# SBUF layout of the FFN stream operands: spacing inside the token and hidden-state regions, with the weight area and everything above it up to `small_at` moved up by 512 bytes

A Trainium2 kernel in raw Bass, reviewed for correctness before it was run.

## The reference

~~~python
import jax, jax.numpy as jnp
from jax import lax
import numpy as np
D_MODEL = 1024
BATCH = 1
SEQ = 512
DEPTH = 1
CHUNK = 64
Q_BLOCK = 128
SB_HEADS = 8
SB_HEAD_DIM = 64
SB_WIDTH = SB_HEADS * SB_HEAD_DIM
RET_HEADS = 4
RET_KEY_DIM = 128
RET_VALUE_DIM = 128
RET_QK_WIDTH = RET_HEADS * RET_KEY_DIM
RET_V_WIDTH = RET_HEADS * RET_VALUE_DIM
D_FF = 4 * D_MODEL
RMS_EPS = 1e-6
GN_EPS = 1e-5
ROPE_BASE = 10000.0
SPLIT_SIZES = (SB_WIDTH, SB_WIDTH, SB_WIDTH,
               RET_QK_WIDTH, RET_QK_WIDTH, RET_V_WIDTH, RET_V_WIDTH,
               D_MODEL, D_MODEL)
SPLIT_POINTS = tuple(int(p) for p in np.cumsum(SPLIT_SIZES)[:-1])
W_IN_COLS = int(sum(SPLIT_SIZES))
kernel_name = "sandwich_macaron_stickbreak_retention_hybrid"
def rms_norm(x, g):
    xf = x.astype(jnp.float32)
    y = xf * lax.rsqrt(jnp.mean(xf * xf, axis=-1, keepdims=True) + RMS_EPS)
    return (y * g.astype(jnp.float32)).astype(x.dtype)
def swiglu(h, w_gate, w_up, w_down):
    return (jax.nn.silu(h @ w_gate) * (h @ w_up)) @ w_down
def rotary(x, pos):
    half = x.shape[-1] // 2
    inv_freq = ROPE_BASE ** (-jnp.arange(half, dtype=jnp.float32) / half)
    ang = pos[:, None] * inv_freq[None, :]
    cos = jnp.cos(ang)[None, :, None, :]
    sin = jnp.sin(ang)[None, :, None, :]
    x1, x2 = x[..., :half], x[..., half:]
    return jnp.concatenate([x1 * cos - x2 * sin, x1 * sin + x2 * cos], axis=-1)
def stick_breaking_attention(q, k, v):
    seq = q.shape[1]
    scale = q.shape[-1] ** -0.5
    outs = []
    for i in range(seq // Q_BLOCK):
        start, end = i * Q_BLOCK, (i + 1) * Q_BLOCK
        qb = q[:, start:end]
        kb = k[:, :end]
        vb = v[:, :end]
        z = jnp.einsum('bqhd,bkhd->bhqk', qb, kb) * scale
        t_pos = start + jnp.arange(Q_BLOCK)
        s_pos = jnp.arange(end)
        causal = s_pos[None, :] < t_pos[:, None]
        log_keep = jnp.where(causal, jax.nn.log_sigmoid(-z), 0.0)
        suffix = lax.cumsum(log_keep, axis=3, reverse=True)
        between = jnp.concatenate(
            [suffix[..., 1:], jnp.zeros_like(suffix[..., :1])], axis=-1)
        w = jnp.where(causal, jnp.exp(jax.nn.log_sigmoid(z) + between), 0.0)
        outs.append(jnp.einsum('bhqk,bkhd->bqhd', w, vb))
    return jnp.concatenate(outs, axis=1)
def retention_chunkwise(q, k, v, log_gamma):
    b, seq, h, dk = q.shape
    dv = v.shape[-1]
    n = seq // CHUNK
    qc = q.reshape(b, n, CHUNK, h, dk)
    kc = k.reshape(b, n, CHUNK, h, dk)
    vc = v.reshape(b, n, CHUNK, h, dv)
    idx = jnp.arange(CHUNK, dtype=jnp.float32)
    diff = idx[:, None] - idx[None, :]
    inner_decay = jnp.where(diff[None] >= 0,
                            jnp.exp(jnp.maximum(diff, 0.0)[None] * log_gamma[:, None, None]),
                            0.0)
    scores = jnp.einsum('bnchd,bnmhd->bnhcm', qc, kc) * inner_decay
    inner = jnp.einsum('bnhcm,bnmhe->bnche', scores, vc)
    k_decay = jnp.exp((CHUNK - 1 - idx)[:, None] * log_gamma[None, :])
    chunk_kv = jnp.einsum('bnmhd,bnmhe->nbhde', kc * k_decay[None, None, :, :, None], vc)
    chunk_decay = jnp.exp(CHUNK * log_gamma)[None, :, None, None]
    def step(state, kv):
        return chunk_decay * state + kv, state
    _, prev_states = lax.scan(step, jnp.zeros((b, h, dk, dv), jnp.float32), chunk_kv)
    q_decay = jnp.exp((idx + 1.0)[:, None] * log_gamma[None, :])
    cross = jnp.einsum('bnchd,nbhde->bnche', qc * q_decay[None, None, :, :, None], prev_states)
    return (inner + cross).reshape(b, seq, h, dv)
def head_group_norm(o):
    mu = jnp.mean(o, axis=-1, keepdims=True)
    var = jnp.mean(jnp.square(o - mu), axis=-1, keepdims=True)
    return (o - mu) * lax.rsqrt(var + GN_EPS)
def setup_inputs(seed: int = 0) -> dict:
    key = jax.random.key(seed)
    ks = jax.random.split(key, 20)
    def dense(k, fan_in, fan_out):
        return jax.random.normal(k, (DEPTH, fan_in, fan_out), jnp.float32) * fan_in ** -0.5
    def gain(k):
        return 1.0 + 0.02 * jax.random.normal(k, (DEPTH, D_MODEL), jnp.float32)
    return {
        "x": jax.random.normal(ks[0], (BATCH, SEQ, D_MODEL), jnp.float32),
        "g_ffn1_pre": gain(ks[1]),
        "g_ffn1_post": gain(ks[2]),
        "w_ffn1_gate": dense(ks[3], D_MODEL, D_FF),
        "w_ffn1_up": dense(ks[4], D_MODEL, D_FF),
        "w_ffn1_down": dense(ks[5], D_FF, D_MODEL),
        "g_mix_pre": gain(ks[6]),
        "w_in": dense(ks[7], D_MODEL, W_IN_COLS),
        "w_proj_sb": dense(ks[8], SB_WIDTH, D_MODEL),
        "w_proj_ret": dense(ks[9], RET_V_WIDTH, D_MODEL),
        "w_out": dense(ks[10], D_MODEL, D_MODEL),
        "g_mix_post": gain(ks[11]),
        "g_ffn2_pre": gain(ks[12]),
        "g_ffn2_post": gain(ks[13]),
        "w_ffn2_gate": dense(ks[14], D_MODEL, D_FF),
        "w_ffn2_up": dense(ks[15], D_MODEL, D_FF),
        "w_ffn2_down": dense(ks[16], D_FF, D_MODEL),
    }
def reference(x, g_ffn1_pre, g_ffn1_post, w_ffn1_gate, w_ffn1_up, w_ffn1_down,
              g_mix_pre, w_in, w_proj_sb, w_proj_ret, w_out, g_mix_post,
              g_ffn2_pre, g_ffn2_post, w_ffn2_gate, w_ffn2_up, w_ffn2_down):
    b, seq, _ = x.shape
    f32 = jnp.float32
    pos = jnp.arange(seq, dtype=f32)
    log_gamma = jnp.log(1.0 - 2.0 ** (-5.0 - jnp.arange(RET_HEADS, dtype=f32)))
    for l in range(DEPTH):
        h = rms_norm(x, g_ffn1_pre[l])
        x = x + 0.5 * rms_norm(swiglu(h, w_ffn1_gate[l], w_ffn1_up[l], w_ffn1_down[l]),
                               g_ffn1_post[l])
        h = rms_norm(x, g_mix_pre[l])
        proj = h @ w_in[l]
        (q_sb, k_sb, v_sb, q_r, k_r, v_r, g_r,
         gate_sb, gate_ret) = jnp.split(proj, SPLIT_POINTS, axis=-1)
        shp_sb = (b, seq, SB_HEADS, SB_HEAD_DIM)
        o_sb = stick_breaking_attention(q_sb.reshape(shp_sb).astype(f32),
                                        k_sb.reshape(shp_sb).astype(f32),
                                        v_sb.reshape(shp_sb).astype(f32))
        o_sb = o_sb.reshape(b, seq, SB_WIDTH).astype(x.dtype)
        shp_qk = (b, seq, RET_HEADS, RET_KEY_DIM)
        qr = rotary(q_r.reshape(shp_qk).astype(f32), pos)
        kr = rotary(k_r.reshape(shp_qk).astype(f32), pos) * RET_KEY_DIM ** -0.5
        vr = v_r.reshape(b, seq, RET_HEADS, RET_VALUE_DIM).astype(f32)
        o_r = head_group_norm(retention_chunkwise(qr, kr, vr, log_gamma))
        o_r = (o_r.reshape(b, seq, RET_V_WIDTH) * jax.nn.silu(g_r.astype(f32))).astype(x.dtype)
        merged = (jax.nn.sigmoid(gate_sb) * (o_sb @ w_proj_sb[l])
                  + jax.nn.sigmoid(gate_ret) * (o_r @ w_proj_ret[l]))
        x = x + rms_norm(merged @ w_out[l], g_mix_post[l])
        h = rms_norm(x, g_ffn2_pre[l])
        x = x + 0.5 * rms_norm(swiglu(h, w_ffn2_gate[l], w_ffn2_up[l], w_ffn2_down[l]),
                               g_ffn2_post[l])
    return x
_drawn_inputs = setup_inputs
def setup_inputs(seed=0):
    import zlib
    import numpy as np
    out = dict(_drawn_inputs(seed))
    spreads = {}
    factors = {'g_ffn1_pre': 2.904,
     'g_ffn1_post': 4.391,
     'g_mix_post': 11.022,
     'g_ffn2_pre': 19.849,
     'g_ffn2_post': 33.831}
    for name, (base, spread) in spreads.items():
        noise = np.random.default_rng([zlib.crc32(name.encode()), seed]).standard_normal(out[name].shape)
        drawn = base * np.exp(spread * noise) if base else spread * noise
        out[name] = __import__('jax').numpy.asarray(drawn.astype(out[name].dtype))
    for name, factor in factors.items():
        out[name] = (out[name] * factor).astype(out[name].dtype)
    return out
~~~

## The kernel before

This version passed the check below.

Parts that the change does not touch are left out, as marked.

~~~python
from contextlib import ExitStack
import numpy as np
import concourse.bass as bass
from concourse import mybir
ALU = mybir.AluOpType
ACT = mybir.ActivationFunctionType
F32 = mybir.dt.float32
F32R = mybir.dt.float32r
P = 128
T = 512
D = 1024
KD = D // P
TT = T // P
FF = 4096
NF = FF // P
SBH, SBD = 8, 64
RH, RD = 4, 128
PAIRS = SBH * SBD // P
RMS_EPS, GN_EPS = 1e-6, 1e-5
ARENA = 212832
UNIT = KD * P
SLOTS = 4
AHEAD = 2
HALF = T // 2
KH = KD // 2
PRODUCTS = 7
NG = NF // 2
PE_ORDER = (1, 2, 6, 7, 5, 4, 3)
SPLIT_ORDER = (1, 2, 7, 6, 5, 4, 3)
DOWN_ORDER = (1, 7, 6, 4, 5, 2, 3)
DOWN_UNITS = 8
CHUNKS = 4
LEFT = 3
PLACE = {7: 0, 5: 1, 4: 2, 3: 3, 1: 4, 2: 5, 6: 6}
RAW11, RAW21, RAW12, RAW22 = range(4)
FIRST_SPLITS = ((RAW11, 0, UNIT), (RAW21, 0, UNIT // 2), (RAW21, UNIT // 2, UNIT // 2), (RAW12, 0, UNIT // 2),
                (RAW12, UNIT // 2, UNIT // 2), (RAW22, 0, UNIT // 2), (RAW22, UNIT // 2, UNIT // 2))
FIRST_FREE = {1: 5, 2: 5, 6: 6}
def made(p, m):
    return p * PRODUCTS + PE_ORDER.index(m) + 1
def splits(p, m):
    return p * PRODUCTS + SPLIT_ORDER.index(m) + 1
U_UP1 = 0
U_DOWN1 = U_UP1 + PRODUCTS * NG
U_V = U_DOWN1 + PRODUCTS * DOWN_UNITS
U_HEADS = U_V + 8
U_MERGE = U_HEADS + 5 * PAIRS
U_OUT = U_MERGE + 4 * KD
U_UP2 = U_OUT + KD
U_DOWN2 = U_UP2 + PRODUCTS * NG
U_END = U_DOWN2 + PRODUCTS * DOWN_UNITS
def raw_turn(u):
    return (u // SLOTS - (PRODUCTS - SLOTS) * NG // SLOTS * ((u >= U_DOWN1) + (u >= U_DOWN2))
            - 9 * ((u >= U_V) + (u >= U_END)))
C_QSB, C_KSB, C_VSB, C_QR, C_KR, C_VR, C_GR, C_GATE_SB, C_GATE_RET = 0, 4, 8, 12, 16, 20, 24, 28, 36
IDENT, EPS, MEAN, NEG_TRI, NEG_ONES = 0, 128, 130, 258, 386
CONST_COLS = 514
CONST_BYTES = 2080
LINE = 2048
def constants():
    p = np.arange(P)
    c = np.zeros((P, CONST_COLS), np.float32)
    c[:, IDENT:IDENT + P] = np.eye(P)
    c[:, MEAN:MEAN + P] = 1.0 / RD
    c[:, NEG_TRI:NEG_TRI + P] = np.where(p[:, None] >= p[None, :], -1.0, 0.0)
    c[:, NEG_ONES:NEG_ONES + P] = -1.0
    c[:, EPS] = RMS_EPS
    c[:, EPS + 1] = GN_EPS
    log_gamma = np.log(1.0 - 2.0 ** (-5.0 - np.arange(RH)))
    lag = np.arange(T)[None, :] - p[:, None]
    decay = np.where(lag[:, None] >= 0, np.exp(np.maximum(lag, 0)[:, None] * log_gamma[None, :, None]), 0.0)
    decay = (decay * RD ** -0.5).astype(np.float32)
    half = RD // 2
    inv = (np.float32(10000.0) ** (-np.arange(half, dtype=np.float32) / np.float32(half))).astype(np.float32)
    ang = (np.arange(T, dtype=np.float32)[None, :] * inv[:, None]).astype(np.float32)
    cos, sin = np.cos(ang.astype(np.float64)), np.sin(ang.astype(np.float64))
    rope = np.stack([np.concatenate([cos, cos]), np.concatenate([sin, -sin])], 1).astype(np.float32)
    return c, decay, rope
FILLS = [("q", 0), ("k", 0)]
for _p in range(PAIRS):
    FILLS += [("qr", _p), ("kr", _p)] + ([("q", _p + 1), ("k", _p + 1)] if _p + 1 < PAIRS else []) + [("g", _p)]
FILL_COL = {"q": C_QSB, "k": C_KSB, "qr": C_QR, "kr": C_KR, "g": C_GR}
SHARE = (15, 13, 11, 9, 6)
def schedule_heads():
    steps = []
    for p in range(PAIRS):
        steps += [[(p, 0, b), (p, 1, b)] for b in reversed(range(TT))]
        steps += [[(p, 2, b), (p, 2, b - 1)] for b in range(TT - 1, 0, -2)]
    fill = [("mm", f, k) for f in range(len(FILLS)) for k in range(KD)]
    fill += [("gate", j, k) for j in range(2) for k in range(KD)]
    per_pair = 12
    gn_at = {3: "a", 5: "d", 7: "e", 8: "g", 9: "f"}
    groups = []
    for n in range(per_pair * PAIRS + 12):
        step, half = n // 2, n % 2
        group = []
        if half == 0:
            if 1 <= step <= len(steps) and steps[step - 1][0][1] < 2:
                group += [("s", tile) for tile in steps[step - 1]]
            if step < len(steps):
                group += [("z", tile) for tile in steps[step]]
            if 2 <= step < len(steps) + 2:
                group += [("o", tile) for tile in steps[step - 2]]
        elif step < len(steps) and steps[step][0][1] < 2:
            group += [("split", tile) for tile in steps[step]]
        p, r = n // per_pair, n % per_pair
        if r == 11 and p < PAIRS:
            group.append(("sb_out", p))
        if p >= 1 and r in gn_at:
            group.append(("gn_" + gn_at[r], p - 1))
        groups.append(group)
    share = [SHARE[b] for b in reversed(range(TT))] + [SHARE[TT]] * (len(steps) // PAIRS - TT)
    dealt = [0]
    for n in range(len(groups)):
        dealt.append(dealt[-1] + share[n // 2 % len(share)])
    lead, last = 2 * KD + 4, per_pair * PAIRS - 6
    need = (len(FILLS) - 1) * KD
    events, at = fill[:lead], lead
    for n, group in enumerate(groups):
        events += group
        if n < last:
            upto = lead + (need - lead) * dealt[n + 1] // dealt[last]
        elif n < last + 2:
            upto = need + KD // 2 * (n + 1 - last)
        else:
            upto = need + KD + (len(fill) - need - KD) * (n - 1 - last) // (len(groups) - last - 2)
        events += fill[at:upto]
        at = upto
    return events
def chain_first(events):
    ordered, held = [], []
    split_ahead = False
    for ev in events:
        if ev[0] == "z" and ev[1][1] < 2:
            split_ahead = True
        if split_ahead and ev[0] in ("mm", "gate"):
            held.append(ev)
            continue
        ordered.append(ev)
        if ev[0] == "split" and ev[1][1] == 1:
            ordered += held
            held, split_ahead = [], False
    return ordered
def build(nc, x, gains, w_gate1, w_up1, w_down1, w_in, w_proj_sb, w_proj_ret, w_out,
          w_gate2, w_up2, w_down2, const, decay_t, rope_t, x_mid, out):
    with ExitStack() as ctx:
        base = -(-nc.sbuf_base // 32) * 32
        ctx.enter_context(nc.sbuf_tensor("arena", [P, ARENA // 4], F32))
        top = [0]
        def place(name, shape, dt=F32, at=None):
            size = -(-int(np.prod(shape[1:])) * 4 // 32) * 32
            off = top[0] if at is None else at
            if at is None:
                top[0] += size
            assert off + size <= ARENA, (name, off + size)
            return nc.alloc_sbuf_tensor_at(name, shape, dt, offset=base + off), off + size
        small_at = ARENA - 5 * 32 - 8 * P - CONST_BYTES
        cst, e = place("cst", [P, CONST_COLS], at=small_at)
        ssq, e = place("ssq", [P, 2 * TT], at=e)
        std, e = place("std", [P, 2 * TT], at=e)
        rstd, e = place("rstd", [P, 2 * TT], at=e)
        v_sum, e = place("v_sum", [P, TT, RH], at=e)
        tri, e = place("tri", [P, 2 * P], F32R, at=e)
        x_tok, _ = place("x_tok", [P, TT, D])
        h_at = top[0]
        h_hi, _ = place("h_hi", [P, KD, T], F32R)
        h_lo, _ = place("h_lo", [P, KD, T], F32R)
        w_raw, _ = place("w_raw", [P, SLOTS, UNIT])
        w_hi, w_lo, w_sum = [], [], []
        for i in range(PRODUCTS):
            if i == SLOTS:
                mix_at = top[0]
            w_hi.append(place(f"w_hi{i}", [P, UNIT], F32R)[0])
            w_sum.append(place(f"w_sum{i}", [P, UNIT], at=top[0])[0])
            w_lo.append(place(f"w_lo{i}", [P, UNIT], F32R)[0])
        act_at = top[0]
        assert act_at % LINE == 0
        act, ea = place("act", [P, 2, 2, NG, HALF], at=act_at)
        a22_hi, e = place("a22_hi", [P, KH, HALF], F32R, at=0)
        a22_lo, e = place("a22_lo", [P, KH, HALF], F32R, at=e)
        s4_hi, e = place("s4_hi", [P, KH, HALF], F32R, at=e)
        s4, _ = place("s4", [P, KH, HALF], at=e)
        s4_lo, e = place("s4_lo", [P, KH, HALF], F32R, at=e)
        assert e == h_at
        a1_hi, e = place("a1_hi", [P, KD, HALF], F32R, at=h_at)
        a1_lo, e = place("a1_lo", [P, KD, HALF], F32R, at=e)
        s1_hi, e = place("s1_hi", [P, KH, HALF], F32R, at=e)
        s1, _ = place("s1", [P, KH, HALF], at=e)
        s1_lo, e = place("s1_lo", [P, KH, HALF], F32R, at=e)
        s2_hi, e = place("s2_hi", [P, KH, HALF], F32R, at=e)
        s2, _ = place("s2", [P, KH, HALF], at=e)
        s2_lo, e = place("s2_lo", [P, KH, HALF], F32R, at=e)
        s3_hi, e = place("s3_hi", [P, KH, HALF], F32R, at=ea)
        s3, _ = place("s3", [P, KH, HALF], at=e)
        s3_lo, e = place("s3_lo", [P, KH, HALF], F32R, at=e)
        a1, e1 = place("a1", [P, KD, HALF], at=e)
        m7_c, _ = place("m7_c", [P, T], at=e)
        m1_c, e = place("m1_c", [P, T], at=e1)
        u2_c, e = place("u2_c", [P, T], at=e)
        assert e <= small_at
        d_sum, e = place("d_sum", [P, DOWN_UNITS, UNIT], at=h_at)
        d_m1_raw = [place(f"d_m1_raw{i}", [P, UNIT], at=at)[0] for i, at in
                    enumerate((ea + 3 * UNIT * 4, ea, ea + UNIT * 4, 0))]
        d_t1 = [place(f"d_t1_{q}", [P, UNIT], at=at)[0] for q, at in
                ((4, ea + 3 * UNIT * 4), (5, 2 * UNIT * 4), (6, 3 * UNIT * 4), (7, ea + 4 * UNIT * 4))]
        l_hi, l_lo, e = [], [], mix_at
        for i in range(LEFT):
            l_hi.append(place(f"l_hi{i}", [P, CHUNKS, HALF], F32R, at=e)[0])
            l_lo.append(place(f"l_lo{i}", [P, CHUNKS, HALF], F32R, at=e + UNIT * 4)[0])
            e += 2 * UNIT * 4
        assert e <= act_at
        d_m1, e = place("d_m1", [P, 2, T], at=ea)
        d_m7, e = place("d_m7", [P, 2, T], at=e)
        d_u2, e = place("d_u2", [P, 2, T], at=e)
        xn_m, e = place("xn_m", [P, 2, D], at=e)
        assert e <= small_at
        g_m, e = place("g_m", [P, 2, D], at=act_at + 2 * NG * HALF * 4)
        junk_m, e = place("junk_m", [P, D], at=e)
        quarter = NG * HALF * 4
        g_f, e = place("g_f", [P, 2, D], at=act_at + 4096)
        b22_hi, e = place("b22_hi", [P, UNIT], F32R, at=e)
        a21_hi, e = place("a21_hi", [P, KH, HALF], F32R, at=act_at + quarter + 4096)
        b22_lo, e = place("b22_lo", [P, UNIT], F32R, at=act_at + quarter + 12288)
        a21_lo, e = place("a21_lo", [P, KH, HALF], F32R, at=act_at + 2 * quarter + 4096)
        xn_f, e = place("xn_f", [P, 2, D], at=act_at + 3 * quarter + 4096)
        junk_f, e = place("junk_f", [P, D], at=e)
        assert e <= ea
        decay, e = place("decay", [P, RH, T], at=mix_at)
        rope, e = place("rope", [P, 2, T], at=e)
        region = e
        assert region % LINE == 0
        en = region + 6 * D * 4
        sp_hi, e2 = place("sp_hi", [P, 2, T], F32R, at=0)
        sp_lo, e2 = place("sp_lo", [P, 2, T], F32R, at=e2)
        gn_c, e2 = place("gn_c", [P, T], at=e2)
        cum_hi, e2 = place("cum_hi", [P, 2, 2, T - P], F32R, at=e2)
        assert e2 <= TT * D * 4
        sp, e3 = place("sp", [P, 2, T], at=region)
        wt, e3 = place("wt", [P, 4, T], at=e3)
        gn_t, e3 = place("gn_t", [P, T], at=e3)
        cum_lo, e3 = place("cum_lo", [P, 2, 2, T - P], F32R, at=e3)
        cum, e3 = place("cum", [P, 2, T - P], at=e3)
        assert e3 <= en
        v_sb, e3 = place("v_sb", [P, TT, T], at=en)
        v_r, e3 = place("v_r", [P, TT, T], at=e3)
        qk_hi, e3 = place("qk_hi", [P, 2, 2, T], F32R, at=e3)
        qk_lo, e3 = place("qk_lo", [P, 2, 2, T], F32R, at=e3)
        qk_r, e3 = place("qk_r", [P, 2, T], at=e3)
        g_r, e3 = place("g_r", [P, T], at=e3)
        proj_t, e3 = place("proj_t", [P, T], at=e3)
        oe = (small_at - 4 * PAIRS * T * 4) // LINE * LINE
        assert e3 <= oe, (e3, oe)
        o_sb_hi, e4 = place("o_sb_hi", [P, PAIRS, T], F32R, at=oe)
        o_sb_lo, e4 = place("o_sb_lo", [P, PAIRS, T], F32R, at=e4)
        o_r_hi, e4 = place("o_r_hi", [P, RH, T], F32R, at=e4)
        gn_l, _ = place("gn_l", [P, RH, T], at=e4)
        o_r_lo, e4 = place("o_r_lo", [P, RH, T], F32R, at=e4)
        sig, e6 = place("sig", [P, 4, T], at=region)
        tm, e6 = place("tm", [P, 2, 2, T], at=e6)
        assert e6 <= en
        m_hi, e5 = place("m_hi", [P, KD, T], F32R, at=en)
        m_lo, e5 = place("m_lo", [P, KD, T], F32R, at=e5)
        assert e5 <= oe, (e5, oe)
        ps = ctx.enter_context(nc.psum_tensor("ps", [P, 8, T], F32))
        def sem(name):
            return ctx.enter_context(nc.semaphore(name))
        raw_full = [sem(f"raw_full{i}") for i in range(SLOTS)]
        w_hi_done, w_lo_done, unit_done = sem("w_hi_done"), sem("w_lo_done"), sem("unit_done")
        ident_in, const_in, tables_in = sem("ident_in"), sem("const_in"), sem("tables_in")
        x_in = [sem(f"x_in{t}") for t in range(TT)]
        g_in = [sem(f"g_in{i}") for i in range(6)]
        y_ready, y_squared, y_std, y_rstd, y_scaled, x_done = (
            sem("y_ready"), sem("y_squared"), sem("y_std"), sem("y_rstd"), sem("y_scaled"), sem("x_done"))
        x_squared, x_std, x_rstd, xn_done, xt_done, h_hi_done, h_lo_done = (
            sem("x_squared"), sem("x_std"), sem("x_rstd"), sem("xn_done"), sem("xt_done"), sem("h_hi_done"),
            sem("h_lo_done"))
        silu_done, a_done = sem("silu_done"), sem("a_done")
        f_sum, l_hi_done, l_lo_done = sem("f_sum"), sem("l_hi_done"), sem("l_lo_done")
        r_load = [sem(f"r_load{q}") for q in range(DOWN_UNITS)]
        r_full = [sem(f"r_full{q}") for q in range(DOWN_UNITS)]
        y_squared_first, y_first = sem("y_squared_first"), sem("y_first")
        m1_in = [sem(f"m1_in{i}") for i in range(SLOTS)]
        t1_made = sem("t1_made")
        r_neg, d_copied, d_summed, y_half, m1_added = (
            sem("r_neg"), sem("d_copied"), sem("d_summed"), sem("y_half"), sem("m1_added"))
        xn_first, xt_first, hi_first, lo_first, w_head_hi, w_head_lo = (
            sem("xn_first"), sem("xt_first"), sem("hi_first"), sem("lo_first"), sem("w_head_hi"), sem("w_head_lo"))
        a1_kept, comb_done, s_hi_done, s_lo_done = sem("a1_kept"), sem("comb_done"), sem("s_hi_done"), sem("s_lo_done")
        t_done, copied, summed = sem("t_done"), sem("copied"), sem("summed")
        x_left = [sem("x_left0"), sem("x_left1")]
        v_ready, v_copied = sem("v_ready"), sem("v_copied")
        q_hi_done, q_lo_done, rope_mul, rope_done, g_copied = (
            sem("q_hi_done"), sem("q_lo_done"), sem("rope_mul"), sem("rope_done"), sem("g_copied"))
        z_ready, l_step, sp_raw, sp_ready, cum_done, s_done = (
            sem("z_ready"), sem("l_step"), sem("sp_raw"), sem("sp_ready"), sem("cum_done"), sem("s_done"))
        w_raw_done, w_masked, w_ret, o_done = sem("w_raw_done"), sem("w_masked"), sem("w_ret"), sem("o_done")
        osb_hi_done, osb_lo_done = sem("osb_hi_done"), sem("osb_lo_done")
        v_summed, v_centred = sem("v_summed"), sem("v_centred")
        x_spilled, x_early, x_back, tri_done = sem("x_spilled"), sem("x_early"), sem("x_back"), sem("tri_done")
        sp_hi_done, sp_lo_done, cum_hi_done, cum_lo_done = (
            sem("sp_hi_done"), sem("sp_lo_done"), sem("cum_hi_done"), sem("cum_lo_done"))
        gn_copied, gn_squared, gn_var, gn_std = (
            sem("gn_copied"), sem("gn_squared"), sem("gn_var"), sem("gn_std"))
        gate_abs, gate_exp, gate_ln, gate_log, gate_scaled, gate_made = (
            sem("gate_abs"), sem("gate_exp"), sem("gate_ln"), sem("gate_log"), sem("gate_scaled"), sem("gate_made"))
        gn_v, or_hi_done, or_lo_done = sem("gn_v"), sem("or_hi_done"), sem("or_lo_done")
        sig_done, tm_done, m_done, m_hi_done, m_lo_done = (
            sem("sig_done"), sem("tm_done"), sem("m_done"), sem("m_hi_done"), sem("m_lo_done"))
        out_stored = sem("out_stored")
        def wait(eng, s, value):
            if isinstance(value, int) and value <= 0:
                return
            eng.wait_ge(s, value)
        def cum_count(i):
            return 6 * (i // 8) + min(i % 8 + 1, 6) if i >= 0 else 0
        def c(col, n=P):
            return cst[:, col:col + n]
        events = schedule_heads()
        score_tiles = [e[1] for e in events if e[0] == "z"]
        sb_tiles = [t for t in score_tiles if t[1] < 2]
        ret_tiles = [t for t in score_tiles if t[1] == 2]
        o_tiles = [e[1] for e in events if e[0] == "o"]
        s_tiles = [e[1] for e in events if e[0] == "s"]
        assert o_tiles == score_tiles and s_tiles == sb_tiles
        O_SB, O_RET, FILL = 4, 5, 6
        GATE_BANK = (6, 7)
        G_PRE1, G_POST1, G_PRE_MIX, G_POST_MIX, G_PRE2, G_POST2 = range(6)
        G_TILE = (g_f[:, 0, :], g_m[:, 0, :], g_m[:, 1, :], g_f[:, 0, :], g_f[:, 1, :], g_m[:, 0, :])
        XN, JUNK = (xn_f, xn_m, xn_f), (junk_f, junk_m, junk_f)
        B_UP, B_M2, B_DOWN = (0, 1), 2, 3
        B_GATE, B_FIRST_UP = ((4, 1), (0, 1)), (2, 3)
        LAST = SLOTS
        def merge_bank(par, j):
            return ((6, 7, 0, 1), (2, 3, 4, 5))[par][j]
        def v_slot(j):
            return j + 1 if j in (4, 5) else j % SLOTS
        def half_units(stage_unit):
            return UNIT // 2 if stage_unit % 4 >= 2 else UNIT
        def unit_cols(u):
            return half_units(u - U_MERGE) if U_MERGE <= u < U_OUT else UNIT
        def bank_pair(t):
            return ps[:, 2 * t:2 * t + 2, :]
        def tok(t):
            return slice(t * P, (t + 1) * P)
        def tile_bank(n, t, dh):
            return (6 + dh, 5 * dh)[t - 2] if n == 0 and t >= 2 else 2 * t + dh
        def block_of(n, t, dh):
            return ps[:, tile_bank(n, t, dh), :].rearrange("p (k c) -> p k c", c=P)
        def channels_of(half):
            return slice(half * KH, (half + 1) * KH)
        def pair_cols(tile):
            return tile[:, :].rearrange("p (f t) -> p f t", f=2)
        def bank_cols(bank):
            return ps[:, bank, :].rearrange("p (f t) -> p f t", f=2)
        def left_of(m, c):
            j, half = {1: (0, 1), 7: (0, 0), 6: (0, 0), 4: (1, 0), 5: (0, 1), 2: (1, 1), 3: (0, 0)}[m]
            return act[:, j, half, c * CHUNKS:(c + 1) * CHUNKS, :]
        SUM_AT = (0, 2, 3, 5, 6, 7, 8, 9, 12, 13, 14, 15, 18, 19, 20, 21)
        T1_AT = {1: (2, 3), 2: (4,), 3: (5,), 4: (6, 7)}
        def t1_at(q):
            return w_raw[:, q, :] if q < SLOTS else d_t1[q - SLOTS][:, :]
        def b11_at(q):
            return w_raw[:, q, :] if q < SLOTS else d_m1_raw[q - SLOTS][:, :]
        def down_banks(m):
            return {1: (4, 6), 2: (4, 6), 6: (5, 7), 5: (5, 7), 3: (5, 7), 7: (0, 2), 4: (0, 2)}[m]
        def bank_two(first):
            return ps[:, first:first + 3:2, :]
        N_T = 4 * (NG - 1)
        T_ORDER = (7, 6, 4, 5)
        N_SUMS = 3 * (NG - 1)
        FIRST_AT = {RAW11: (w_hi[PLACE[1]], w_lo[PLACE[1]]), RAW21: (w_hi[PLACE[2]], w_lo[PLACE[2]]),
                    RAW12: (w_hi[PLACE[6]], w_lo[PLACE[6]]), RAW22: (b22_hi, b22_lo)}
        block = ctx.enter_context(nc.Block())
        @block.sync
        def _(sp_eng):
            def load(u, slot, src, cols=UNIT):
                sp_eng.wait_ge(w_lo_done, u - (SLOTS - 1))
                dst = w_raw[:, slot, 0:cols].rearrange("p (k c) -> p k c", k=src.shape[1])
                sp_eng.dma_start(dst, src).then_inc(raw_full[slot], 16)
            def cols(w, f):
                return w.rearrange("(k p) c -> p k c", p=P)[:, :, bass.ts(f, P)]
            def rows(w, f):
                return w[bass.ts(f, P), :].rearrange("p (k c) -> p k c", k=KD)
            def gain(i):
                sp_eng.dma_start(G_TILE[i], gains[i].unsqueeze(0).broadcast_to([P, D])).then_inc(g_in[i], 16)
            def ffn_loads(fi, u0, wg, wu, wd, x_src):
                ud = u0 + PRODUCTS * NG
                def block(slot, p):
                    w = wg if slot in (RAW11, RAW21) else wu
                    d0 = 0 if slot in (RAW11, RAW12) else KH
                    return w.rearrange("(k p) c -> p k c", p=P)[:, d0:d0 + KH, bass.ts(p, 2 * P)]
                def fetch(slot, src, used=None):
                    if used is not None:
                        sp_eng.wait_ge(*used)
                    dst = w_raw[:, slot, :].rearrange("p (k c) -> p k c", k=src.shape[1])
                    sp_eng.dma_start(dst, src).then_inc(raw_full[slot], 16)
                def pair(p):
                    fetch(RAW11, block(RAW11, p), (t_done, p * 4 + (fi * N_T - 4)))
                    fetch(RAW12, block(RAW12, p))
                    fetch(RAW21, block(RAW21, p))
                    fetch(RAW22, block(RAW22, p), (w_lo_done, p * PRODUCTS + u0))
                for slot in range(SLOTS):
                    wait(sp_eng, w_lo_done, u0 - SLOTS + slot + 1)
                    fetch(slot, block(slot, 0))
                    if fi == 0 and slot < 2:
                        first_tile(2 + slot)
                if fi:
                    for t in range(TT):
                        sp_eng.wait_ge(x_done, TT + t + 1)
                        sp_eng.dma_start(x_mid[tok(t), :], x_tok[:, t, :]).then_inc(x_left[t // 2], 16)
                for slot, parts in ((RAW11, 1), (RAW21, 3), (RAW12, 5), (RAW22, 7)):
                    fetch(slot, block(slot, 1), (w_lo_done, u0 + parts))
                with sp_eng.Fori(2, NG) as p:
                    pair(p)
                def down_block(m, q):
                    j, d = m
                    return wd.rearrange("(g j p) c -> p g j c", j=2, p=P)[:, 2 * q:2 * q + 2, j, d * T:(d + 1) * T]
                def sum_load(m, q):
                    dst = d_sum[:, q, :].rearrange("p (g c) -> p g c", g=2)
                    sp_eng.dma_start(dst, down_block(m, q)).then_inc(r_load[q], 16)
                sp_eng.wait_ge(t_done, (fi + 1) * N_T)
                def m1_load(i):
                    dst = d_m1_raw[i][:, :].rearrange("p (g c) -> p g c", g=2)
                    sp_eng.dma_start(dst, down_block((0, 0), SLOTS + i)).then_inc(m1_in[i], 16)
                fetch(RAW11, down_block((0, 0), RAW11))
                fetch(RAW21, down_block((0, 0), RAW21))
                sp_eng.wait_ge(comb_done, 8 * fi + 8)
                m1_load(0)
                sp_eng.wait_ge(unit_done, ud - PRODUCTS + PE_ORDER.index(2) + 1)
                for q in range(4):
                    sum_load((0, 1), q)
                fetch(RAW12, down_block((0, 0), RAW12))
                fetch(RAW22, down_block((0, 0), RAW22), (w_lo_done, ud))
                sp_eng.wait_ge(unit_done, ud - PRODUCTS + PE_ORDER.index(7) + 1)
                m1_load(1)
                m1_load(2)
# ... lines 437 to 492 left out
            sp_eng.wait_ge(s_done, len(sb_tiles))
            sp_eng.wait_ge(gn_v, 2 * PAIRS)
            for t in range(TT):
                sp_eng.dma_start(x_tok[:, t, :], x_mid[tok(t), :]).then_inc(x_back, 16)
# ... lines 497 to 512 left out
        def _(pe):
# ... lines 514 to 543 left out
            def transposed(n, t):
                pe.wait_ge(xn_done, TT * n + t + 1)
                for k in range(KD):
                    mm = pe.transpose(ps[:, tile_bank(n, t, k // KH), tok(k % KH)], XN[n][:, t % 2, k * P:(k + 1) * P],
                                      c(IDENT))
                mm.then_inc(xt_done, 1)
# ... lines 550 to 552 left out
            def transposed_half(t, half):
                pe.wait_ge(xn_done if half else xn_first, t + 1)
                for k in range(KH):
                    mm = pe.transpose(ps[:, 2 * t + half, tok(k)], XN[0][:, t, (half * KH + k) * P:(half * KH + k + 1) * P],
                                      c(IDENT))
                mm.then_inc(xt_done if half else xt_first, 1)
            def first_gate_head():
                pe.wait_ge(lo_first, 2)
                wh, wl = FIRST_AT[RAW11]
                for part in range(2):
# ... lines 563 to 566 left out
                    for f in range(2):
                        o = ps[:, B_GATE[0][0], f * HALF:(f + 1) * HALF]
                        for k in (2 * part, 2 * part + 1):
                            cols = slice((2 * k + f) * P, (2 * k + f + 1) * P)
# ... lines 571 to 576 left out
            def blocks(bank, weights, hi, lo, first, last):
                for f in range(2):
                    o = ps[:, bank, f * HALF:(f + 1) * HALF]
                    for k in range(KH):
                        col = (2 * k + f) * P
                        wh, wl = weights[0][:, col:col + P], weights[1][:, col:col + P]
                        pe.matmul(o, wh, hi[:, k, :], start=first and f == 0 and k == 0, stop=False,
                                  skip_group_check=True)
                        pe.matmul(o, wh, lo[:, k, :], start=False, stop=False, skip_group_check=True)
                        mm = pe.matmul(o, wl, hi[:, k, :], start=False, stop=last and k == KH - 1,
                                       skip_group_check=True)
                return mm
            A11, A12 = (a1_hi[:, 0:KH], a1_lo[:, 0:KH]), (a1_hi[:, KH:KD], a1_lo[:, KH:KD])
            A21, A22 = (a21_hi, a21_lo), (a22_hi, a22_lo)
            def product_of(m, bank):
                stream = {1: A11, 2: A12, 3: (s4_hi, s4_lo), 4: A22, 5: (s1_hi, s1_lo), 6: (s2_hi, s2_lo),
                          7: (s3_hi, s3_lo)}[m]
                blocks(bank, (w_hi[PLACE[m]], w_lo[PLACE[m]]), *stream, m in (1, 2, 7), m in (2, 3, 4)
# ... lines 595 to 771 left out
            for ev in events:
# ... lines 773 to 787 left out
                elif ev[0] == "z":
                    p, hh, b = ev[1]
                    W = T - b * P
# ... lines 791 to 812 left out
                elif ev[0] == "s":
                    p, hh, b = ev[1]
                    W = T - b * P
# ... lines 816 to 831 left out
                elif ev[0] == "o":
                    p, hh, b = ev[1]
                    W = T - b * P
# ... lines 835 to 857 left out
                elif ev[0] == "gn_d":
                    pe.wait_ge(gn_copied, ev[1] + 1)
                    pe.wait_ge(gn_squared, ev[1] + 1)
                    pe.matmul(ps[:, O_RET, :], c(MEAN), gn_t[:, :], start=True, stop=True).then_inc(gn_var, 1)
            pe.wait_ge(osb_lo_done, PAIRS)
            def merge(d, par, waits, first=0):
                for j, (hi, lo, nk) in enumerate(((h_hi, h_lo, KD), (h_hi, h_lo, KD),
                                                  (o_sb_hi, o_sb_lo, PAIRS), (o_r_hi, o_r_lo, RH))):
                    if j < first:
                        continue
# ... lines 868 to 925 left out
        def _(act_eng):
# ... lines 927 to 972 left out
            def stream_hi(n, t):
                act_eng.wait_ge(xt_done, TT * n + t + 1)
                if n == 1 or t < 2:
                    o = h_hi if n == 1 else a1_hi
                    act_eng.activation(o[:, :, tok(t)], bank_pair(t).rearrange("p b (k c) -> p (b k) c", c=P), ACT.Copy
                                       ).then_inc(h_hi_done, 1)
                else:
# ... lines 980 to 982 left out
                    act_eng.activation(a21_hi[:, :, tok(t - 2)], block_of(n, t, 0), ACT.Copy)
                    act_eng.activation(a22_hi[:, :, tok(t - 2)], block_of(n, t, 1), ACT.Copy).then_inc(h_hi_done, 1)
            def stream_hi_half(t, half):
                act_eng.wait_ge(xt_done if half else xt_first, t + 1)
                act_eng.activation(a1_hi[:, channels_of(half), tok(t)], block_of(0, t, half), ACT.Copy
                                   ).then_inc(h_hi_done if half else hi_first, 1)
            def head_hi():
# ... lines 990 to 996 left out
            def comb_hi(fi, m):
                hi, whole = {6: (s2_hi, s2), 7: (s3_hi, s3), 5: (s1_hi, s1), 3: (s4_hi, s4)}[m]
                act_eng.wait_ge(comb_done, 8 * fi + {7: 5, 6: 6, 3: 7, 5: 8}[m])
                act_eng.activation(hi[:, :, :], whole[:, :, :], ACT.Copy).then_inc(s_hi_done, 1)
# ... lines 1001 to 1223 left out
            for ev in chain_first(events):
# ... lines 1225 to 1238 left out
                elif ev[0] == "z":
                    p, hh, b = ev[1]
                    W = T - b * P
# ... lines 1242 to 1258 left out
                elif ev[0] == "split" and ev[1][1] == 0:
                    b = ev[1][2]
                    W = T - b * P
# ... lines 1262 to 1274 left out
                elif ev[0] == "s":
                    p, hh, b = ev[1]
                    W = T - b * P
# ... lines 1278 to 1355 left out
        def _(dve):
# ... lines 1357 to 1404 left out
            def stream_lo_half(t, half):
                dve.wait_ge(h_hi_done if half else hi_first, t + 1)
                cs = channels_of(half)
                dve.tensor_tensor(a1_lo[:, cs, tok(t)], block_of(0, t, half), a1_hi[:, cs, tok(t)].bitcast(F32),
                                  ALU.subtract).then_inc(h_lo_done if half else lo_first, 1)
            def head_lo():
# ... lines 1411 to 1414 left out
            def stream_lo(n, t):
                dve.wait_ge(h_hi_done, TT * n + t + 1)
                if n == 1 or t < 2:
                    hi, lo = (h_hi, h_lo) if n == 1 else (a1_hi, a1_lo)
                    dve.tensor_tensor(lo[:, :, tok(t)], bank_pair(t).rearrange("p b (k c) -> p (b k) c", c=P),
                                      hi[:, :, tok(t)].bitcast(F32), ALU.subtract).then_inc(h_lo_done, 1)
                else:
                    dve.tensor_tensor(a21_lo[:, :, tok(t - 2)], block_of(n, t, 0), a21_hi[:, :, tok(t - 2)].bitcast(F32),
                                      ALU.subtract)
                    dve.tensor_tensor(a22_lo[:, :, tok(t - 2)], block_of(n, t, 1), a22_hi[:, :, tok(t - 2)].bitcast(F32),
                                      ALU.subtract).then_inc(h_lo_done, 1)
            def half(tile, t):
                return tile[:, :, tok(t - 2)]
            def stream_sums(n, t):
                made_before = 4 * n + 4 * (t - 2)
                dve.wait_ge(a1_kept, n + t - 1)
                dve.tensor_tensor(half(s3, t), a1[:, 0:KH, tok(t - 2)], block_of(n, t, 0), ALU.subtract).then_inc(comb_done, 1)
                dve.wait_ge(comb_done, made_before + 1)
                dve.tensor_tensor(half(s2, t), block_of(n, t, 1), half(s3, t), ALU.subtract).then_inc(comb_done, 1)
                if n:
                    dve.wait_ge(x_left[1], 32)
                dve.wait_ge(comb_done, made_before + 2)
                dve.tensor_tensor(half(s4, t), a1[:, KH:KD, tok(t - 2)], half(s2, t), ALU.subtract).then_inc(comb_done, 1)
                dve.tensor_tensor(half(s1, t), half(s2, t), a1[:, 0:KH, tok(t - 2)], ALU.add).then_inc(comb_done, 1)
            def comb_lo(fi, m):
                dve.wait_ge(s_hi_done, 4 * fi + (6, 7, 5, 3).index(m) + 1)
                hi, lo, whole = {6: (s2_hi, s2_lo, s2), 7: (s3_hi, s3_lo, s3), 5: (s1_hi, s1_lo, s1),
                                 3: (s4_hi, s4_lo, s4)}[m]
                if m in (6, 7):
                    dve.wait_ge(comb_done, 8 * fi + 8)
# ... lines 1445 to 1734 left out
            for ev in chain_first(events):
# ... lines 1736 to 1768 left out
                elif ev[0] == "z":
                    p, hh, b = ev[1]
                    W = T - b * P
# ... lines 1772 to 1784 left out
                elif ev[0] == "split" and ev[1][1] == 0:
                    b = ev[1][2]
                    W = T - b * P
# ... lines 1788 to 1916 left out
_WEIGHTS = ("w_ffn1_gate", "w_ffn1_up", "w_ffn1_down", "w_in", "w_proj_sb", "w_proj_ret", "w_out",
            "w_ffn2_gate", "w_ffn2_up", "w_ffn2_down")
_GAINS = ("g_ffn1_pre", "g_ffn1_post", "g_mix_pre", "g_mix_post", "g_ffn2_pre", "g_ffn2_post")
def kernel(**inputs):
# ... lines 1921 to 1924 left out
    def give(name, a):
        a = np.ascontiguousarray(a)
        arrays[name] = a
        aps[name] = nc.dram_tensor(name, a.shape, F32, kind="ExternalInput").ap()
# ... lines 1929 to 1932 left out
    x_mid = nc.dram_tensor("x_mid", (T, D), F32, kind="Internal").ap()
    out = nc.dram_tensor("out", (T, D), F32, kind="ExternalOutput").ap()
# ... lines 1935 to 1939 left out
~~~

## The change

The change separates the feed-forward stream operands (`a22`, `s4`, `a1`, `s1`, `s2`, high and low parts, except `a22_hi` from `a22_lo`) by small 32-byte pads, so that they no longer sit back to back on 4 KiB boundaries. A gap of `GAP = 512` bytes before `w_raw` makes room for the pads, and the buffers from `w_raw` up to `small_at` move up by the same amount. The alignment asserts and the rounding of `oe` are relaxed from 2048 to 512 bytes to fit. No instruction, wait or semaphore changes.

~~~diff
--- before.py
+++ after.py
@@ -56,8 +56,9 @@
 IDENT, EPS, MEAN, NEG_TRI, NEG_ONES = 0, 128, 130, 258, 386
 CONST_COLS = 514
 CONST_BYTES = 2080
 LINE = 2048
+GAP = 512
 def constants():
     p = np.arange(P)
     c = np.zeros((P, CONST_COLS), np.float32)
     c[:, IDENT:IDENT + P] = np.eye(P)
@@ -164,8 +165,10 @@
         x_tok, _ = place("x_tok", [P, TT, D])
         h_at = top[0]
         h_hi, _ = place("h_hi", [P, KD, T], F32R)
         h_lo, _ = place("h_lo", [P, KD, T], F32R)
+        raw_at = top[0] + GAP
+        top[0] = raw_at
         w_raw, _ = place("w_raw", [P, SLOTS, UNIT])
         w_hi, w_lo, w_sum = [], [], []
         for i in range(PRODUCTS):
             if i == SLOTS:
@@ -173,24 +176,25 @@
             w_hi.append(place(f"w_hi{i}", [P, UNIT], F32R)[0])
             w_sum.append(place(f"w_sum{i}", [P, UNIT], at=top[0])[0])
             w_lo.append(place(f"w_lo{i}", [P, UNIT], F32R)[0])
         act_at = top[0]
-        assert act_at % LINE == 0
+        assert act_at % GAP == 0
         act, ea = place("act", [P, 2, 2, NG, HALF], at=act_at)
-        a22_hi, e = place("a22_hi", [P, KH, HALF], F32R, at=0)
+        a22_hi, e = place("a22_hi", [P, KH, HALF], F32R, at=32)
         a22_lo, e = place("a22_lo", [P, KH, HALF], F32R, at=e)
-        s4_hi, e = place("s4_hi", [P, KH, HALF], F32R, at=e)
-        s4, _ = place("s4", [P, KH, HALF], at=e)
-        s4_lo, e = place("s4_lo", [P, KH, HALF], F32R, at=e)
-        assert e == h_at
-        a1_hi, e = place("a1_hi", [P, KD, HALF], F32R, at=h_at)
-        a1_lo, e = place("a1_lo", [P, KD, HALF], F32R, at=e)
-        s1_hi, e = place("s1_hi", [P, KH, HALF], F32R, at=e)
-        s1, _ = place("s1", [P, KH, HALF], at=e)
-        s1_lo, e = place("s1_lo", [P, KH, HALF], F32R, at=e)
-        s2_hi, e = place("s2_hi", [P, KH, HALF], F32R, at=e)
-        s2, _ = place("s2", [P, KH, HALF], at=e)
-        s2_lo, e = place("s2_lo", [P, KH, HALF], F32R, at=e)
+        s4_hi, e = place("s4_hi", [P, KH, HALF], F32R, at=e + 32)
+        s4, _ = place("s4", [P, KH, HALF], at=e + 32)
+        s4_lo, e = place("s4_lo", [P, KH, HALF], F32R, at=e + 32)
+        assert e <= h_at + 128
+        a1_hi, e = place("a1_hi", [P, KD, HALF], F32R, at=h_at + 128)
+        a1_lo, e = place("a1_lo", [P, KD, HALF], F32R, at=e + 32)
+        s1_hi, e = place("s1_hi", [P, KH, HALF], F32R, at=e + 32)
+        s1, _ = place("s1", [P, KH, HALF], at=e + 32)
+        s1_lo, e = place("s1_lo", [P, KH, HALF], F32R, at=e + 32)
+        s2_hi, e = place("s2_hi", [P, KH, HALF], F32R, at=e + 32)
+        s2, _ = place("s2", [P, KH, HALF], at=e + 32)
+        s2_lo, e = place("s2_lo", [P, KH, HALF], F32R, at=e + 32)
+        assert e <= raw_at
         s3_hi, e = place("s3_hi", [P, KH, HALF], F32R, at=ea)
         s3, _ = place("s3", [P, KH, HALF], at=e)
         s3_lo, e = place("s3_lo", [P, KH, HALF], F32R, at=e)
         a1, e1 = place("a1", [P, KD, HALF], at=e)
@@ -227,9 +231,9 @@
         assert e <= ea
         decay, e = place("decay", [P, RH, T], at=mix_at)
         rope, e = place("rope", [P, 2, T], at=e)
         region = e
-        assert region % LINE == 0
+        assert region % GAP == 0
         en = region + 6 * D * 4
         sp_hi, e2 = place("sp_hi", [P, 2, T], F32R, at=0)
         sp_lo, e2 = place("sp_lo", [P, 2, T], F32R, at=e2)
         gn_c, e2 = place("gn_c", [P, T], at=e2)
@@ -247,9 +251,9 @@
         qk_lo, e3 = place("qk_lo", [P, 2, 2, T], F32R, at=e3)
         qk_r, e3 = place("qk_r", [P, 2, T], at=e3)
         g_r, e3 = place("g_r", [P, T], at=e3)
         proj_t, e3 = place("proj_t", [P, T], at=e3)
-        oe = (small_at - 4 * PAIRS * T * 4) // LINE * LINE
+        oe = (small_at - 4 * PAIRS * T * 4) // GAP * GAP
         assert e3 <= oe, (e3, oe)
         o_sb_hi, e4 = place("o_sb_hi", [P, PAIRS, T], F32R, at=oe)
         o_sb_lo, e4 = place("o_sb_lo", [P, PAIRS, T], F32R, at=e4)
         o_r_hi, e4 = place("o_r_hi", [P, RH, T], F32R, at=e4)
~~~

## The check

The check is the build for the chip, then a run in the instruction-level simulator with its race detector on. The run must end, and the outputs must be finite and agree with the reference within bounds. The ways it can end:

A. it passes
B. a data race: two accesses to the same memory (SBUF, PSUM or DRAM) that nothing orders, a PSUM bank conflict among them
C. a semaphore race: a wait that different increments can meet, or an increment or clear that is not ordered with a wait and can change what the wait sees
D. deadlock or hang: instructions wait on each other for ever, whether the build finds the cycle, the simulator stops, or the run times out
E. NaN or inf turns up in an output or on the way
F. wrong values: finite, but they differ from the reference by more than the check allows
G. a read of memory that was never written or still holds another tile's data, or an access out of bounds
H. the build refuses the kernel: no space, an operand or instruction that the hardware rules do not allow, or a check of the builder such as low-precision accumulation
I. the chip stops the program with an error

## The review, before the run

Only addresses change, so the question is which buffers share bytes now and did not before, and whether the old waits still cover them.

**Capacity.**
- `small_at` = 212832 − 160 − 1024 − 2080 = 209568.
- `raw_at` = 49152 + 512 = 49664, `mix_at` = 98816, `act_at` = 123392 (241·512), `ea` = 188928.
- `u2_c`, `xn_m` and `d_t1` for q = 7 all end at 209408, below `small_at`. Safe.
- `l_hi`/`l_lo` end at 98816 + 24576 = 123392, exactly `act_at`. Safe.
- `region` = 111104 = 217·512 and `en` = 135680.
- `proj_t` ends at 176640. `oe` = 176800 // 512 · 512 = 176640, so `assert e3 <= oe` holds with equality.
- `o_r_lo` ends at 209408. Safe.

Everything from `w_raw` up to `small_at` moves by the same 512 bytes, so sharing inside that area is unchanged. All offsets stay multiples of 32.

**Stream operands.** These now move relative to `x_tok`, `h_hi`, `h_lo` and `d_sum`, none of which moves.
- `a22_hi` is 32..4128 and `a22_lo` is 4128..8224.
- `s4_hi` is 8256..12352. `s4`/`s4_lo` is 12384..16480.
- `a1_hi` is 16512..24704 and `a1_lo` is 24736..32928.
- `s1_hi` is 32960..37056 and `s1_lo` is 37088..41184.
- `s2_hi` is 41216..45312 and `s2_lo` is 45344..49440.

None overlaps another, and the asserts `e <= h_at + 128` and `e <= raw_at` hold. The asserts compare the stream operands only with each other and with `raw_at`. They do not check later tenants of the same bytes.

**Least trusted place: `d_sum` against `s4_lo`.** `d_sum` is still placed with `at=h_at`, so `d_sum[:, 0, :]` is 16384..20480. `s4_lo` used to end exactly at `h_at`, as the removed `assert e == h_at` required. It now ends at 16480, so the two share 96 bytes. Those are the last 24 columns of `s4_lo[:, 3, :]`.

The SP engine fills `d_sum` units 0..3 after `sp_eng.wait_ge(unit_done, ud - PRODUCTS + PE_ORDER.index(2) + 1)`. For FFN1, `ud` is 112, so the wait is for 107: products 1 and 2 of the last pair. That was right when units 0..3 covered exactly `a1_hi` and `a1_lo`, which feed products 1 and 2 (`A11`, `A12`).

`s4_lo` feeds product 3 through `3: (s4_hi, s4_lo)`. Product 3 is last in `PE_ORDER = (1, 2, 6, 7, 5, 4, 3)`, hence the 112th unit. When the wait passes at 107, PE still has `pe.matmul(o, wh, lo[:, k, :], ...)` with k = 3 to run on those bytes.

The earlier SP waits, on `t_done` and `comb_done`, say nothing about product 3 of the last pair. So the DMA write in `sum_load((0, 1), 0)` and this PE read are unordered. The detector should report them in FFN1; without it, `w_down` values would replace part of a low-order operand.

**Similar spills, less certain.**
- The tail of `s1_lo` (40960..41184, product 5) now lies in `d_sum` unit 6, formerly exactly `s2_hi` (product 6, which runs earlier). The load of unit 6 is in omitted lines.
- In FFN2, the last 32 bytes of `a22_lo` lie in `x_tok` tile 2, whose store counts on `x_left[1]`. The visible `x_left[1]` wait stands before the `s4` sum, and its order against the t = 3 low split is not shown.
- In FFN1, the `a22` spills into tiles 1 and 2 come from the t = 3 writes. Those follow the transposes of all four tiles. Safe.
- The tail of `a1_lo` (32768..32928) in unit 4 belongs to product 2, which ends early. Safe if unit 4 waits for product 5, as the old layout needed.

**Semaphores, PSUM, numerics.** No counts, banks or arithmetic change. No new wait can form a cycle.

Chances: A 4%, B 90%, C 1%, D 0.5%, E 0.5%, F 2.5%, G 0.5%, H 0.8%, I 0.2%.

Forecast: B

## The result

The version failed with a data race.

~~~text
RaceCondition: Single-core race (core 0)
READ(s4_lo_85) without proper synchronization with prior op WRITE(d_sum_101) that updates r_load0 to 16, but this READ only waited on r_load0 >= 0. The prior op is SDMA packets on HWDGE queue of SP (qSPDynamicHW) engines 0,1,2,3,4,5,6,7,8,9,10,11,12,13,14,15 (#72 on engine 0).
Prior Instruction I-209 :  SP DMACopy wait:S[unit_done]>=107 out=[dt.float32@d_sum_101_set:[[8192, 128], [512, 2], [1, 512]]] in=[dt.float32@w_ffn1_down_set+512:[[1024, 128], [262144, 2], [1, 512]]] queue=qSPDynamicHW mode=Copy oob_is_err=True cce_op=AluOpType.bypass single_packet=False ant_dge_precooked=True  update:S[r_load0]+=16
Current Instruction I-1392 :  PE Matmult out=[dt.float32@ps_set+512:[[4096, 128], [1, 256]]] in=[dt.float32r@s4_lo_85_set+768:[[1024, 128], [1, 256]], dt.float32r@w_hi3_68_set+768:[[1024, 128], [1, 128]]] start_tensor_calc=False stop_tensor_calc=False tile_size=(128, 128) tile_position=(0, 0) 
~~~

## The repair

A later version passed the same check. Against the failing version:

~~~diff
--- before.py
+++ after.py
@@ -173,21 +173,21 @@
         for i in range(PRODUCTS):
             if i == SLOTS:
                 mix_at = top[0]
             w_hi.append(place(f"w_hi{i}", [P, UNIT], F32R)[0])
             w_sum.append(place(f"w_sum{i}", [P, UNIT], at=top[0])[0])
             w_lo.append(place(f"w_lo{i}", [P, UNIT], F32R)[0])
         act_at = top[0]
         assert act_at % GAP == 0
         act, ea = place("act", [P, 2, 2, NG, HALF], at=act_at)
-        a22_hi, e = place("a22_hi", [P, KH, HALF], F32R, at=32)
+        a22_hi, e = place("a22_hi", [P, KH, HALF], F32R, at=0)
         a22_lo, e = place("a22_lo", [P, KH, HALF], F32R, at=e)
-        s4_hi, e = place("s4_hi", [P, KH, HALF], F32R, at=e + 32)
+        s4_hi, e = place("s4_hi", [P, KH, HALF], F32R, at=e + 64)
         s4, _ = place("s4", [P, KH, HALF], at=e + 32)
         s4_lo, e = place("s4_lo", [P, KH, HALF], F32R, at=e + 32)
         assert e <= h_at + 128
         a1_hi, e = place("a1_hi", [P, KD, HALF], F32R, at=h_at + 128)
         a1_lo, e = place("a1_lo", [P, KD, HALF], F32R, at=e + 32)
         s1_hi, e = place("s1_hi", [P, KH, HALF], F32R, at=e + 32)
         s1, _ = place("s1", [P, KH, HALF], at=e + 32)
         s1_lo, e = place("s1_lo", [P, KH, HALF], F32R, at=e + 32)
         s2_hi, e = place("s2_hi", [P, KH, HALF], F32R, at=e + 32)
@@ -196,19 +196,19 @@
         assert e <= raw_at
         s3_hi, e = place("s3_hi", [P, KH, HALF], F32R, at=ea)
         s3, _ = place("s3", [P, KH, HALF], at=e)
         s3_lo, e = place("s3_lo", [P, KH, HALF], F32R, at=e)
         a1, e1 = place("a1", [P, KD, HALF], at=e)
         m7_c, _ = place("m7_c", [P, T], at=e)
         m1_c, e = place("m1_c", [P, T], at=e1)
         u2_c, e = place("u2_c", [P, T], at=e)
         assert e <= small_at
-        d_sum, e = place("d_sum", [P, DOWN_UNITS, UNIT], at=h_at)
+        d_sum, e = place("d_sum", [P, DOWN_UNITS, UNIT], at=h_at + 128)
         d_m1_raw = [place(f"d_m1_raw{i}", [P, UNIT], at=at)[0] for i, at in
                     enumerate((ea + 3 * UNIT * 4, ea, ea + UNIT * 4, 0))]
         d_t1 = [place(f"d_t1_{q}", [P, UNIT], at=at)[0] for q, at in
                 ((4, ea + 3 * UNIT * 4), (5, 2 * UNIT * 4), (6, 3 * UNIT * 4), (7, ea + 4 * UNIT * 4))]
         l_hi, l_lo, e = [], [], mix_at
         for i in range(LEFT):
             l_hi.append(place(f"l_hi{i}", [P, CHUNKS, HALF], F32R, at=e)[0])
             l_lo.append(place(f"l_lo{i}", [P, CHUNKS, HALF], F32R, at=e + UNIT * 4)[0])
             e += 2 * UNIT * 4
~~~

## Which parts matter

Each of these was run through the same check:

- only the part of the repair at lines 182 to 184 (from `a22_hi, e = place("a22_hi", [P, KH, HALF], F32R, at=32)`) of the failing version: failed with a data race, as before
- only the part of the repair at lines 205 to 205 (from `d_sum, e = place("d_sum", [P, DOWN_UNITS, UNIT], at=h_at)`) of the failing version: failed with a data race ("RaceCondition: Single-core race (core 0) / WRITE(a22_lo_82) without proper synchronization with prior op READ(x_tok_55) that updates x_left1 to 16, but this WRITE only waited on x_left1 >= 0. The prior op is SDMA packets on HWDGE queue of SP (qSPDynamicHW) engines 0,1,2,3,4,5,6,7,8,9,10,11,12,13,14,15 (#193 on engine 0). / Prior Instruction I-415 :  SP DMACopy wait:S[x_done]>=7 out=[dt.float32@x_mid_set+262144:[[1024, 128], [1, 1024]]] in=[dt.float32@x_tok_55_set+2048:[[4096, 128], [1, 1024]]] queue=qSPDynamicHW mode=Copy oob_is_err=True cce_op=AluOpType")

## Why

**The fault.** The change moves the stream operands inside the low region but leaves `d_sum` at `at=h_at`. The removed `assert e == h_at` had forced `s4_lo` to end exactly where `d_sum` begins. Its replacement, `assert e <= h_at + 128`, permits an overlap.

With the pads, `s4_lo` occupies bytes 12384..16480, and `d_sum[:, 0, :]` occupies 16384..20480. They share 96 bytes, which are columns 232..255 of `s4_lo[:, 3, :]`.

**Order of events.**
- Before it runs `sum_load((0, 1), q)`, SP waits for `ud - PRODUCTS + PE_ORDER.index(2) + 1`. With `ud` = 7·16 = 112 this is 107, the value in the message.
- At 107, products 1 and 2 of the last FFN1 pair are done. That was enough while units 0..3 (16384..32768) covered exactly `a1_hi` and `a1_lo`.
- `s4_lo` feeds product 3, which stands last in `PE_ORDER` and is unit 112.
- The reported DMA writes `d_sum` at offset 0 from `w_ffn1_down` + 512, which is `(0, 1)` with q = 0.
- The reported matmul reads `s4_lo` + 768 against `w_hi3` + 768. That is product 3 (`PLACE[3]` is 3) with k = 3, f = 0, the row that contains the shared bytes.

The message reads "READ ... only waited on r_load0 >= 0" because the detector met the DMA first. The order that is missing is the opposite one: the DMA should come after product 3.

**A second fault.** `a22_hi` at 32 puts `a22_lo` at 4128..8224. Its last 32 bytes lie in `x_tok` tile 2 (8192..12288).

In FFN2, SP stores that tile to `x_mid` under `x_left[1]`. The visible wait on `x_left[1]` stands in `stream_sums`, before `s4` is written, and does not guard the low split. By the slices, only the t = 3 split touches those bytes; the message as printed does not include the writing instruction. In the old layout `a22` filled tiles 0 and 1 exactly.

**What the repair does.** Two of its lines are at work.
- `d_sum` at `h_at + 128` starts at 16512, beyond the end of `s4_lo`. Unit 0 then begins exactly at `a1_hi`, so the old wait fits again.
- `a22_hi` at 0 ends `a22_lo` at 8192, outside tile 2.

The part runs show that both are needed. Lines 182 to 184 alone failed as before. Line 205 alone passed the first race and stopped at the `a22_lo` race. Each line removes shared bytes, so it cures the fault and does not merely hide it from the detector.

The third changed line, `s4_hi` at `e + 64`, keeps `s4_hi` at 8256, where it already stood. By arithmetic `e + 32` would also be free of both overlaps (not run).

`GAP`, `raw_at`, the relaxed modulo asserts and the rounding of `oe` play no part in either race, and the repair leaves them alone.

**Not settled.** The repaired layout still shares bytes across products. For example, the tail of `s1_lo` (41088..41184) lies in `d_sum` unit 6 (41088..45184). The check accepts it, so lines left out above presumably order it. The `x_left[0]` wait that should cover `a22` is also left out above.

## On a chip

The fault would be real on a chip: the Trainium skill's architecture page calls unsynchronised access to the same memory a real hazard, and no wait holds this DMA back until product 3 has read its operand. If the data lands early, `w_ffn1_down` values replace part of the low-order operand in 24 columns, and product 3 is computed from wrong data. Whether it lands early enough is not shown.

## The review in hindsight

The review was right, in letter and in place. The deciding step was to set the new end of `s4_lo` (16480) against a tenant that had not moved: "`d_sum` is still placed with `at=h_at`". It then turned the SP wait into 107 and saw that product 3 is unit 112. The tool's message has the same buffers and the same number.

It also listed the `a22_lo` tail in `x_tok` tile 2 under `x_left[1]`, though as "less certain". The run of line 205 alone shows that this is a second race. The visible code went a long way towards it: `stream_lo` as printed waits only for `h_hi_done`, while the `x_left[1]` wait sits in `stream_sums`.

One real gap remains. The review names `x_tok`, `h_hi`, `h_lo` and `d_sum` as the unmoved buffers. It omits `d_m1_raw[3]` at 0, the `d_t1` units at `2 * UNIT * 4` and `3 * UNIT * 4`, and `sp_hi`, `sp_lo`, `gn_c` and `cum_hi`, placed from 0, which alias the same low bytes. No run above shows a race there.

## What to carry to other kernels

When a change pads or shifts buffers, list every other tenant of the same bytes, including those placed by a fixed `at=`, and intersect the new ranges one by one. A wait on a product count covers only the reads of the products inside that count; 96 bytes of a later product's operand were enough to break it here. Treat an equality assert that becomes an inequality as a removed guarantee, and look for the code that relied on it. After one overlap is found, go on: this layout had a second one, hidden behind the first.
